# A change to a kernel

A Trainium2 kernel in raw Bass. Each change is traced through the code before it is run; then its result is given, and at the end why.

## The inputs

From the reference program:

~~~python
D_MODEL = 1024
BATCH = 1
SEQ = 1024
DEPTH = 1
POOL_WINDOWS = (2, 4, 8, 16)
N_POOL_GROUPS = len(POOL_WINDOWS)
POOL_WIDTH = D_MODEL
POOL_GROUP = POOL_WIDTH // N_POOL_GROUPS
HEAD_DIM = 64
N_Q_HEADS = D_MODEL // HEAD_DIM
N_KV_HEADS = 2
GQA_GROUP = N_Q_HEADS // N_KV_HEADS
WINDOW = 128
BLOCK = 128
ROPE_DIM = HEAD_DIM // 4
ROPE_THETA = 500000.0
Q_WIDTH = N_Q_HEADS * HEAD_DIM
KV_WIDTH = N_KV_HEADS * HEAD_DIM
D_FF = 2816
CONV_WIDTH = 3
EPS = 1e-6
IN_WIDTH = POOL_WIDTH + Q_WIDTH + 2 * KV_WIDTH + 2 * D_MODEL
DEPTH_2 = 2
CTX_LEN = 256
GRID_W = 64
Q_BLOCK = 128
ROPE_THETA_2 = 10000.0
NORM_EPS = 1e-6
N_MIXERS = 2
GQA_HEADS = 16
GQA_KV_HEADS = 4
GQA_GROUP_2 = GQA_HEADS // GQA_KV_HEADS
GQA_HEAD_DIM = 64
GQA_WIDTH = GQA_HEADS * GQA_HEAD_DIM
GQA_KV_WIDTH = GQA_KV_HEADS * GQA_HEAD_DIM
GQA_IN_COLS = 2 * GQA_KV_WIDTH + 2 * GQA_WIDTH
GQA_CTX_COLS = 2 * GQA_KV_WIDTH
MLA_HEADS = 16
MLA_NOPE = 64
MLA_ROPE = 32
MLA_V = 64
MLA_Q_LORA = 384
def setup_inputs(seed=0):
    out = dict(first_inputs(seed))
    for name, value in second_inputs(seed + 1).items():
        if name != "x":
            out[name + "_2"] = value
    return out
def setup_inputs(seed=0):
    import zlib
    import numpy as np
    out = dict(_drawn_inputs(seed))
    spreads = {}
    factors = {'b_gate': 2.956,
     'q_norm': 8.0,
     'k_norm': 8.0,
     'sinks': 8.0,
     'conv_b': 4.179,
     'ctx_2': 8.0,
     'c_ctx_2': 4.734,
     'l0_b_mod_2': 8.0,
     'l0_norm_2': 8.0,
     'l0_q_norm_2': 8.0,
     'l0_k_norm_2': 8.0,
     'l1_b_mod_2': 8.0,
     'l1_norm_2': 8.0,
     'l1_kv_a_norm_2': 8.0,
     'l1_q_a_norm_2': 8.0,
     'l1_w_q_b_2': 5.495,
     'l1_q_norm_2': 8.0,
     'l1_k_nope_norm_2': 8.0,
     'l1_k_rope_norm_2': 8.0}
    for name, (base, spread) in spreads.items():
        noise = np.random.default_rng([zlib.crc32(name.encode()), seed]).standard_normal(out[name].shape)
        drawn = base * np.exp(spread * noise) if base else spread * noise
        out[name] = __import__('jax').numpy.asarray(drawn.astype(out[name].dtype))
    for name, factor in factors.items():
        out[name] = (out[name] * factor).astype(out[name].dtype)
    return out
~~~

## The kernel

This version passes the check below. Parts that the changes do not touch are left out, as marked.

~~~python
from contextlib import ExitStack
import numpy as np
import concourse.bass as bass
from concourse import mybir
F32 = mybir.dt.float32
R32 = mybir.dt.float32r
I32 = mybir.dt.int32
ALU = mybir.AluOpType
ACT = mybir.ActivationFunctionType
AX = mybir.AxisListType
P = 128
D = 1024
KT = D // P
S = 1024
CTX = 256
N = S + CTX
C = 512
DFF = 2816
FT = DFF // P
# ... lines 20 to 22 left out
PAD = 16
MASKED = -1e30
LN_EXP = "natural_log_exp_and_others"
CHUNKS_X = [(0, C), (C, C)]
CHUNKS_ALL = [(0, C), (C, C), (S, CTX)]
# ... lines 28 to 34 left out
VEC_AT = {}
# ... lines 36 to 58 left out
    def __init__(self, spec, p0, u0):
        self.name, self.array, self.first, self.panels, self.cols, upp = spec
        self.units_of = {"kv": [2, 8], "l0_v": [10, 0], "l1_a": [2, 2, 2, 3, 3, 3], "l1_knv": [0] * 4, "l1_qg": [4, 2] * 8}.get(self.name) or [upp] * self.panels
        self.upp = upp
        self.p0, self.u0 = p0, u0
        self.units = sum(self.units_of)
# ... lines 65 to 76 left out
def mixed_program(nc, A, out):
    ctx = ExitStack()
    with ctx:
        def sem(name):
            return ctx.enter_context(nc.semaphore(name))
        def dram(name, shape):
            return nc.dram_tensor(name, shape, F32, kind="Internal").ap()
        class Scope:
            def __init__(self):
                self.stack = ExitStack()
            def sb(self, name, shape, dt=F32, side="left"):
                return self.stack.enter_context(nc.sbuf_tensor(name, shape, dt, side=side))
# ... lines 89 to 95 left out
        MOD = base.sb("MOD", [P, 48, 2])
        MOD_A = [base.sb(f"MOD_A{l}", [P, KT, 2]) for l in range(2)]
        ident = base.sb("ident", [P, P], R32)
        ident_f = base.sb("ident_f", [P, P])
        ones = base.sb("ones", [P, P], R32)
        blocks = base.sb("blocks", [P, P], R32)
        zero = base.sb("zero", [P, 1])
        PBX = ctx.enter_context(nc.psum_tensor("PBX", [P, 3 * C], F32))
        PB = [PBX[:, b * C:b * C + C] for b in range(3)]
        PMX = ctx.enter_context(nc.psum_tensor("PMX", [P, 3 * C], F32))
        PD = [ctx.enter_context(nc.psum_tensor(f"PD{b}", [P, C], F32)) for b in range(2)]
# ... lines 107 to 125 left out
        def end_phase(eng, name, wait=True):
# ... lines 127 to 130 left out
        def wait_phase(eng, k, on_pe=True):
# ... lines 132 to 134 left out
        def pairs(eng, count, body, peel=False):
# ... lines 136 to 181 left out
        def split_stream(pool, st, norm=None):
# ... lines 183 to 199 left out
        def ring_sp(sp, st, beside=None):
# ... lines 201 to 211 left out
        def project(pe, st, chunks, HH, HL, banks, kt=KT, ready=None, beside=None, first=None, sums=None, tail=None):
# ... lines 213 to 274 left out
        def add_residual(dve, st, chunks, banks, gate=None, beside=None, to=None):
# ... lines 276 to 352 left out
            def __init__(self, name, scope, chunks, gain, shift, HH, HL, src, first=0, kt=KT, dim=D, ring=4):
                self.RING = ring
                self.src, self.first, self.kt, self.dim = src, first, kt, dim
                self.chunks, self.gain, self.shift, self.HH, self.HL = chunks, gain, shift, HH, HL
                self.SQ = [scope.sb(f"{name}_sq{b}", [P, C]) for b in range(self.RING)]
                self.T = [scope.sb(f"{name}_t{b}", [P, C]) for b in range(2)]
                self.RS = [scope.sb(f"{name}_rs{b}", [P, C]) for b in range(2)]
                self.sq, self.acc, self.rs, self.t, self.hi, self.lo = norm_sems
                self.j0, self.c0 = norms_before
                norms_before[0] += len(chunks) * kt
                norms_before[1] += len(chunks)
# ... lines 364 to 432 left out
            def __init__(self, st, chunks, gain, shift, T):
                self.st, self.chunks, self.gain, self.shift = st, chunks, gain, shift
                self.order = [2, 0, 1] if len(chunks) > st.upp else list(range(len(chunks)))
                self.nch = len(chunks)
                self.T = T
                self.sq, self.acc, self.sum, self.rs, self.t, self.hi, self.lo = ahead_sems
                self.j0, self.c0, self.a0 = ahead_before
                ahead_before[0] += KT * len(chunks)
                ahead_before[1] += len(chunks)
                ahead_before[2] += KT * len(chunks) + 1
# ... lines 443 to 520 left out
        HH = h1.sb("h1_hi", [P, KT, S], R32, "right")
        HL = h1.sb("h1_lo", [P, KT, S], R32, "right")
# ... lines 523 to 534 left out
        UP, SA, SB = [pool_scope.sb(f"pool_{x}", [P, PAD + S]) for x in ("u", "sa", "sb")]
# ... lines 536 to 619 left out
            def __init__(self, name, scope):
                def two(what, dt=F32):
                    return [scope.sb(f"{name}_{what}{b}", [P, C], dt) for b in range(2)]
                self.ZG, self.SQ, self.RS = two("zg"), two("sq"), two("rs")
                self.QH, self.QL = two("qh", R32), two("ql", R32)
                self.ZS, self.T1 = scope.sb(f"{name}_zs", [P, C]), scope.sb(f"{name}_t1", [P, C])
# ... lines 626 to 628 left out
            def __init__(self, units, bufs, rows, dim, gain, sums, tables, mask, evacuated=None):
                self.evacuated = unit_evac if evacuated is None else evacuated
                self.b, self.rows, self.dim, self.gain, self.sums = bufs, rows, dim, gain, sums
                self.tables, self.mask = tables, mask
                self.links = 6 if tables else 2
                (self.sq, self.mean, self.rs, self.link, self.split, *self.stored) = head_sems
                self.j0, self.l0 = heads_before
                heads_before[0] += units
                heads_before[1] += units * self.links
# ... lines 638 to 686 left out
        def body_units(st, chunks, per_panel=1):
            return [(s, m, c, o, n) for s in range(2) for m in range(per_panel) for c, (o, n) in enumerate(chunks)]
        def lagged(eng, st, U, begin, finish, finish_first=False, after=None):
# ... lines 690 to 701 left out
        def heads_act(act, hd, st, chunks, banks, per_panel=1):
# ... lines 703 to 711 left out
        def heads_dve(dve, hd, st, chunks, per_panel=1):
# ... lines 713 to 722 left out
        def heads_pe(pe, hd, st, chunks, banks, HH, HL, kt=KT, per_panel=1, width=P, ready=None):
# ... lines 724 to 739 left out
        def heads_sp(sp, hd, st, chunks, stores, per_panel=1):
# ... lines 741 to 752 left out
            def __init__(self, name, scope, width):
                self.width = width
                self.VH = [scope.sb(f"{name}_hi{b}", [P, width], R32) for b in range(2)]
                self.VL = [scope.sb(f"{name}_lo{b}", [P, width], R32) for b in range(2)]
                self.hi, self.stored = sem(f"{name}_hi"), [sem(f"{name}_stored{b}") for b in range(2)]
# ... lines 758 to 877 left out
        B = P
# ... lines 879 to 908 left out
        X = x_scope.sb("X", [P, KT, N], side="right")
# ... lines 910 to 1017 left out
            def bcast(K):
                pe.wait_ge(a1["diag"], K + 1)
                if K:
                    pe.wait_ge(a1["row"], K)
                pe.matmul(swa_BC, ones[:, :], swa_D[K % 2][:, :, :], start=True, stop=True).then_inc(a1["bcast"], 1)
# ... lines 1023 to 1114 left out
            def probs(K):
                m = 2 * B if K % 8 < 7 else B
                act.wait_ge(a1["scores"], K + 1)
                if K >= 2:
                    act.wait_ge(a1["lo"], K - 1)
                s = swa_S[K % 2][:, :].rearrange("p (h s) -> p h s", h=2)[:, :, 0:m]
                act.activation(swa_PF[K % 2][:, :, 0:m], s, ACT.Exp, scale=sc).then_inc(a1["exp"], 1)
                if K >= 3:
                    act.wait_ge(a1["pv"], K - 2)
                act.wait_ge(a1["exp"], K + 1)
                act.activation(swa_PH[K % 4][:, :, 0:m], swa_PF[K % 2][:, :, 0:m], ACT.Copy).then_inc(a1["hi"], 1)
            def rden(f):
                act.wait_ge(a1["den"], f + 1)
                if f:
                    act.wait_ge(a1["fin"], f)
                act.activation(swa_RD[0:64], swa_DN[64:128], ACT.Ln).then_inc(a1["rden"], 1)
                act.wait_ge(a1["rden"], 2 * f + 1)
                act.activation(swa_RD[0:64], swa_RD[0:64], ACT.Exp, scale=-1.0).then_inc(a1["rden"], 1)
# ... lines 1133 to 1179 left out
        def swa_dve(dve):
# ... lines 1181 to 1225 left out
            def final(f):
# ... lines 1227 to 1234 left out
                T = swa_T[:, :, :].rearrange("p t s -> p (t s)")
# ... lines 1236 to 1239 left out
                dve.tensor_tensor(MIX[:, p, tok], MIX[:, p, tok], T, ALU.add).then_inc(a1["fin"], 1)
# ... lines 1241 to 1287 left out
        class MixSplit:
            def __init__(self, name, scope, src, n):
                self.src, self.n = src, n
                self.H = scope.sb(f"{name}_hi", [P, KT, n], R32)
                self.L = scope.sb(f"{name}_lo", [P, KT, n], R32)
                self.hi, self.lo = sem(f"{name}_hi_done"), sem(f"{name}_lo_done")
# ... lines 1294 to 1355 left out
        def ffn_pe(pe):
            for g, (f0, nf) in enumerate(FFN_GROUPS):
                project(pe, STREAM[f"up{g}"], CHUNKS_X, FH, FL, 4, ready=norm2.ready(pe) if g == 0 else None,
                        first="together" if g == 0 else None, sums=lambda c: norm2.pe_sum(pe, c))
# ... lines 1360 to 1378 left out
        def ffn_dve(dve):
            for s in range(2):
                dve.memset(CU[s][:, 0:2], 0.0).then_inc(conv_pad, 1)
            dve.sem_inc(conv_step, CR_CONV)
            dve.sem_inc(hidden, CR_HID)
            for g, (f0, nf) in enumerate(FFN_GROUPS):
                st = STREAM[f"up{g}"]
                with dve.Fori(0, nf) as i:
                    for s in range(2):
                        dve.wait_ge(unit_evac, i * 4 + (EVAC_CREDIT + st.u0 + 2 * s + 2))
                        dve.wait_ge(hidden, i * 3 + (3 * f0 + CR_HID))
                        at, col = VEC_AT["conv_w"], s * FT + f0
# ... lines 1391 to 1393 left out
                        dve.tensor_scalar(y, CU[s][:, 2:2 + S], w(2), VEC[:, bass.ds(i + (VEC_AT["conv_b"] + col), 1)],
                                          ALU.mult, ALU.add).then_inc(conv_step, 1)
                        for j in (1, 0):
                            dve.wait_ge(conv_step, i * 6 + (6 * f0 + CR_CONV + 3 * s + 2 - j))
                            dve.scalar_tensor_tensor(out=y, in0=CU[s][:, j:j + S], scalar=w(j), in1=y,
                                                     op0=ALU.mult, op1=ALU.add).then_inc(conv_step, 1)
# ... lines 1400 to 1402 left out
                    dve.tensor_tensor(h, CY[0][:, :], CY[1][:, :], ALU.mult).then_inc(hidden, 1)
                    dve.wait_ge(hidden, i * 3 + (3 * f0 + CR_HID + 1))
                    dve.tensor_tensor(CY[1][:, :], CY[0][:, :], CY[1][:, :], ALU.mult).then_inc(hidden, 1)
# ... lines 1406 to 1412 left out
        class SiluGates:
            def __init__(self, name, scope, st, chunks, banks):
                self.st, self.chunks, self.banks = st, chunks, banks
                self.U = 2 * len(chunks)
                self.before = st.first // 2 * 16
                self.G = [scope.sb(f"{name}{u}", [P, C]) for u in range(self.U)]
                self.stored = gate_stored
# ... lines 1420 to 1426 left out
            def act(self, act):
                if not self.before:
                    for u in range(self.U):
                        act.sem_inc(self.stored[u], 16)
                with act.Fori(0, self.st.panels // 2) as i:
                    for u in range(self.U):
# ... lines 1433 to 1435 left out
                        act.activation(self.G[u][:, 0:n], BANK[u % self.banks][:, 0:n], ACT.Silu).then_inc(unit_evac, 1)
            def sp(self, sp):
                def body(i, last):
                    load_next(sp, self.st, i, last)
                    for u in range(self.U):
                        s, c = divmod(u, len(self.chunks))
                        o, n = self.chunks[c]
                        sp.wait_ge(unit_evac, i * self.U + (EVAC_CREDIT + self.st.u0 + u + 1))
                        sp.dma_start(gate_d[bass.ds(i * 2 + (self.st.first + s), 1), :, o:o + n].rearrange("o p n -> (o p) n"),
                                     self.G[u][:, 0:n]).then_inc(self.stored[u], 16)
# ... lines 1446 to 1521 stand in the diff
                k %= self.SB
                mine = self.dve_lo(k)
                count = sum(1 for x in range(k + 1) if self.dve_lo(x) == mine)
                n = self.n_dve if mine else self.n_pool
                eng.wait_ge(self.lo_dve if mine else self.lo_pool, i * n + (b * n + count))
            def load_kv(self, sp, q, kv_row):
                K, V = self.K[q], self.V[q]
                kh, kl = kh_d[bass.ds(kv_row, 64), :], kl_d[bass.ds(kv_row, 64), :]
                if self.mla:
                    parts = [(K[0][0:64, :], kh), (K[1][0:64, :], kl)]
                else:
                    parts = [(K[0][0:64, :], kh), (K[0][64:128, :], kl), (K[1][0:64, :], kh)]
# ... lines 1534 to 1537 left out
            def load_q(self, sp, q, h):
                Q, r = self.Q[q], self.dim
                qh, ql = qh_d[bass.ds(h * r, r), 0:self.nq], ql_d[bass.ds(h * r, r), 0:self.nq]
                parts = [(Q[0][0:r, :], qh), (Q[1][0:r, :], ql)] + ([] if self.mla else [(Q[0][64:128, :], qh)])
# ... lines 1542 to 1546 left out
            def const_dve(self, dve, q):
                dve.memset(self.V[q][0][:, :, 64:128].bitcast(F32), 1.0).then_inc(self.const[q], 1)
                dve.memset(self.V[q][1][:, :, 64:128].bitcast(F32), 0.0).then_inc(self.const[q], 1)
                dve.memset(self.K[q][0 if self.mla else 1][self.row:self.row + 1, :].bitcast(F32), 1.0)\
                   .then_inc(self.const[q], 1)
            def sp(self, sp, beside=None):
                if self.mla:
                    self.const_sp(sp, 1)
# ... lines 1555 to 1679 stand in the diff
                def body(i, last):
                    for k in range(self.SB):
                        if not self.dve_lo(k):
# ... lines 1683 to 1731 stand in the diff
        LH = lay0.sb("l0_hi", [P, KT, N], R32)
        LL = lay0.sb("l0_lo", [P, KT, N], R32)
        l0norm.into(LH, LL)
        TAB0 = [lay0.sb(f"l0_table{t}", [P, N]) for t in range(2)]
        tmp = Scope()
        gates0 = SiluGates("l0_gate1", tmp, STREAM["l0_g1"], CHUNKS_ALL, 6)
        tmp.close()
        tables_loaded = sem("tables_loaded")
        tmp = Scope()
# ... lines 1741 to 1745 left out
        tmp = Scope()
# ... lines 1747 to 1773 left out
        NT = N // P
# ... lines 1775 to 1777 left out
        def l0v_pe(pe):
# ... lines 1779 to 1781 left out
            for t in range(NT):
                unit_begin(pe, st.u0 + t, 4)
                tok = slice(t * P, (t + 1) * P)
                for k in range(KT):
                    w = slice(k % 4 * 256, k % 4 * 256 + 256)
# ... lines 1787 to 1789 left out
        def l0v_act(act):
            values0.act(act, STREAM["l0_v"], 1, NT, 0, 4)
        def l0v_dve(dve):
            values0.dve(dve, STREAM["l0_v"], 1, NT, 0, 4)
# ... lines 1794 to 1800 stand in the diff
        mod_w0 = [tmp.sb(f"mod_w0{s}", [P, 1024])[:, :] for s in range(2)]
        cond_s0 = [tmp.sb(f"cond_s0{j}", [P, 1024])[:, :] for j in range(2)]
        split_l0 = MixSplit("mix_l0", tmp, MIX0, N)
        tmp.close()
# ... lines 1805 to 1836 left out
        QAH, QAL = [lora.sb(f"qa_{x}", [P, 3, S], R32) for x in ("hi", "lo")]
# ... lines 1838 to 1855 left out
        tmp = Scope()
        norm_qa = Norm("norm_qa", tmp, CHUNKS_X, lambda k, c: vec("l1_qa_gain", k), no_shift, QAH, QAL, RAW, 0, 3, 3 * P, 2)
        tmp.close()
        tmp = Scope()
# ... lines 1860 to 1863 left out
        tmp = Scope()
# ... lines 1865 to 1876 left out
        mla_first = head_buffers("mla", early1, 0, "mla", S, "right")
# ... lines 1878 to 1991 left out
        def knv_pe(pe):
# ... lines 1993 to 2009 left out
            def key(j):
# ... lines 2011 to 2019 left out
                for k in range(2):
                    at = m * 2 * P + k * P
# ... lines 2022 to 2042 left out
        def knv_act(act):
# ... lines 2044 to 2053 left out
            def scale(j):
# ... lines 2055 to 2146 left out
        def qg_sp(sp):
# ... lines 2148 to 2150 left out
            def body(i, last):
# ... lines 2152 to 2162 left out
                for u in range(4):
                    m, c = divmod(u, 2)
                    o, n = CHUNKS_X[c]
                    at = i * 192 + m * 96
# ... lines 2167 to 2176 left out
        def qg_pe(pe):
# ... lines 2178 to 2181 left out
            def body(i, last):
                def head(u):
# ... lines 2184 to 2188 left out
                    for k in range(3):
                        at = m * 288 + k * 96
# ... lines 2191 to 2234 left out
        def qg_act(act):
            st = STREAM["l1_qg"]
            for c in range(2):
                act.sem_inc(g1_stored[c], 16)
# ... lines 2239 to 2253 left out
        def qg_dve(dve):
            st = STREAM["l1_qg"]
            mla.const_dve(dve, 0)
            def body(i, last):
                for u in range(4):
                    o, n = CHUNKS_X[u % 2]
                    heads_ql.dve_finish(dve, i * 6 + (EVAC_CREDIT + st.u0 + u + 1), i * 4 + u, u % 2, o, n, i * 2 + u // 2)
                    if u >= 2 and not last:
                        split_lo(dve, st, u - 2, i * 2 + u, (576, 1024)[u - 2])
            pairs(dve, 8, body)
        X2 = lat.sb("X2", [P, KT, S], side="right")
# ... lines 2265 to 2271 stand in the diff
        tmp.close()
        mix_last.close()
        def unpark_sp(sp):
            for k in range(KT):
                sp.dma_start(X2[:, k, :], x_d[k]).then_inc(x_unparked, 16)
        out_stored = sem("out_stored")
        def l1_gate(n, c):
            return MOD[:, :, 0:1][:, bass.ds(n + 40, 1), :].rearrange("p o n -> p (o n)")
# ... lines 2280 to 2293 left out
        def _(sp):
# ... lines 2295 to 2338 left out
        def _(act):
# ... lines 2340 to 2381 left out
        def _(dve):
# ... lines 2383 to 2428 left out
        def _(pe):
# ... lines 2430 to 2468 left out
        def _(pool):
# ... lines 2470 to 2489 left out
def _panels(w, width, kt=None):
# ... lines 2491 to 2496 left out
def _axial(rot):
    axis = rot // 2
    inv = np.power(np.float32(10000.0), -np.arange(0, axis, 2, dtype=np.float32) / np.float32(axis)).astype(np.float32)
    row = np.repeat(np.arange(S // 64, dtype=np.float32), 64)
# ... lines 2501 to 2504 left out
    ones, zeros = np.ones((rot, CTX)), np.zeros((rot, CTX))
# ... lines 2506 to 2602 left out
~~~

## The check

Each version is built for the chip and then run in the instruction-level simulator with its race detector on. The run must end, and the outputs must be finite and agree with the reference within bounds. A version can fail by a data race, a semaphore race, a deadlock, NaN or inf, wrong values, a read of memory that it has not written, or a refusal by the build. The simulator fills memory that was never written with NaN and refuses most reads of bytes that still belong to an earlier tile.

## Change 1, to the kernel above

~~~diff
--- before.py
+++ after.py
@@ -1446,76 +1446,86 @@
                 pairs(sp, self.st.panels // 2, body)
                 for u in range(self.U):
                     sp.wait_ge(self.stored[u], self.before + 16 * (self.st.panels // 2 + 1))
-        CR_PV2, CR_SC, CR_B, CR_E, CR_ROW2, CR_R, CR_N, CR_FIN2 = 4, 1, 2, 2, 1, 1, 2, 1
+        CR_SC, CR_N, CR_FIN2 = 1, 3, 1
         def head_buffers(name, scope, q, layout, nq, side="left"):
             kr, qr = ((97, 96), (97, 96)) if layout == "mla" else ((P, 65), (P, 65))
             return ([scope.sb(f"{name}_k{a}{q}", [kr[a], N], R32, side) for a in range(2)],
                     [scope.sb(f"{name}_q{a}{q}", [qr[a], nq], R32, side) for a in range(2)],
                     [scope.sb(f"{name}_v{a}{q}", [P, N // P, P], R32, side) for a in range(2)])
         class Attention:
-            LAG = 3
-            def __init__(self, name, scope, chunks, keys, scale, layout, mix, first):
+            LAG = 4
+            def __init__(self, name, scope, chunks, keys, scale, layout, mix, first, ring):
                 self.name, self.chunks, self.keys, self.scale, self.mix = name, chunks, keys, scale, mix
                 self.mla = layout == "mla"
                 self.row = 96 if self.mla else 64
                 self.K, self.Q, self.V = zip(first, head_buffers(name, scope, 1, layout, chunks[-1][0] + chunks[-1][1]))
                 self.G = scope.sb(f"{name}_gate", [P, chunks[-1][0] + chunks[-1][1]])
-                self.PF = [scope.sb(f"{name}_pf{b}", [P, C]) for b in range(4)]
-                self.PH = [scope.sb(f"{name}_ph{b}", [P, C], R32) for b in range(4)]
-                self.PL = [scope.sb(f"{name}_pl{b}", [P, C], R32) for b in range(4)]
-                self.D = [scope.sb(f"{name}_d{b}", [P, 4, P], R32) for b in range(2)]
-                self.M = [scope.sb(f"{name}_m{b}", [P, 4]) for b in range(2)]
+                self.PF = [scope.sb(f"{name}_pf{b}", [P, C]) for b in range(ring)]
+                self.PH = [scope.sb(f"{name}_ph{b}", [P, C], R32) for b in range(ring)]
+                self.PL = [scope.sb(f"{name}_pl{b}", [P, C], R32) for b in range(ring)]
+                self.M = scope.sb(f"{name}_m", [P, 4, 3])
+                self.NEG = scope.sb(f"{name}_neg", [P, 4, 32])
+                self.ROW = scope.sb(f"{name}_row", [P, C])
                 self.dim = 96 if self.mla else 64
                 self.nq = chunks[-1][0] + chunks[-1][1]
                 self.load_inc = 16 * (6 if self.mla else 8)
                 self.const_n = 3 + (32 if self.mla else 0)
                 self.const = [sem(f"{name}_const{q}") for q in range(2)]
-                self.RD = scope.sb(f"{name}_rd", [64, C])
-                self.T = scope.sb(f"{name}_t", [P, C])
+                self.RD = scope.sb(f"{name}_rd", [P, C])
                 self.loaded = [sem(f"{name}_loaded{q}") for q in range(2)]
                 self.gate_loaded = sem(f"{name}_gate_loaded")
-                (self.max, self.red, self.diag, self.bcast, self.row_done, self.scores, self.exp, self.hi,
+                (self.max, self.red, self.neg, self.turned, self.row_done, self.scores, self.exp, self.hi,
                  self.lo_pool, self.lo_dve, self.pv, self.rden, self.norm, self.fin) = [sem(f"{name}_{x}") for x in (
-                     "max", "red", "diag", "bcast", "row", "scores", "exp", "hi", "lo_pool", "lo_dve", "pv",
+                     "max", "red", "neg", "turned", "row", "scores", "exp", "hi", "lo_pool", "lo_dve", "pv",
                      "rden", "norm", "fin")]
-                self.S = [PB[0], PB[1]]
-                self.BC = PB[2]
-                self.O = [PD[0], PD[1]]
-                self.steps = [(q, c, t, x == 0, x == len(keys[c]) - 1) for q in range(2) for c in range(len(chunks))
-                              for x, t in enumerate(keys[c])]
+                self.S = [PB[0], PB[1], PB[2]] + [PMX[:, 2 * C:3 * C]] * self.mla
+                self.NS, self.NP = len(self.S), len(self.PF)
+                self.O = [PD[0], PD[1], PMX[:, 2 * C:3 * C]][:len(chunks)]
+                self.MX = [PMX[:, 0:C], PMX[:, C:2 * C]]
+                self.groups = [[(t,) for t in keys[c]] if len(keys[c]) > 2 else [tuple(keys[c])]
+                               for c in range(len(chunks))]
+                self.steps = [(q, c, g, x == 0, x == len(self.groups[c]) - 1) for q in range(2)
+                              for c in range(len(chunks)) for x, g in enumerate(self.groups[c])]
                 self.SB = len(self.steps)
                 self.NC = len(chunks)
+                def tile(steps, at, t):
+                    return [(steps[p], at, t, p) for p in range(3)]
                 if self.mla:
-                    plan = [(2 * t, "max", (0, 1), t) for t in range(4)] + [(8, "bcast", (0, 1), 0)]
-                    plan += [(10 + 2 * t, "max", (1, 0), t) for t in range(4)] + [(18, "bcast", (1, 0), 0)]
+                    plan = [u for t in range(1, 4) for u in tile((2 * t - 2, 2 * t - 1, 2 * t - 1), (0, 1), t)]
+                    plan += [u for t in range(4) for u in tile((10 + 2 * t, 11 + 2 * t, 11 + 2 * t), (1, 0), t)]
+                    plan += tile((18, 19, 19), (1, 1), 0)
                 else:
-                    plan = [(2 * t, "max", (0, 1), t) for t in range(4)] + [(8, "bcast", (0, 1), 0)]
-                    plan += [(8 + 2 * t, "max", (0, 2), t) for t in range(2)] + [(12, "bcast", (0, 2), 0)]
-                    plan += [(12 + 2 * t, "max", (1, 0), t) for t in range(4)] + [(21, "bcast", (1, 0), 0)]
+                    plan = [u for t in range(1, 4) for u in tile((2 * t - 2, 2 * t - 1, 2 * t - 1), (0, 1), t)]
+                    plan += [(7 + t, (0, 2), t, 0) for t in range(2)]
+                    plan += [u for t in range(4) for u in tile((11 + 2 * t, 12 + 2 * t, 12 + 2 * t), (1, 0), t)]
+                    plan += tile((19, 20, 20), (1, 1), 0)
                 self.plan = plan
-                self.NT = sum(1 for p in plan if p[1] == "max")
+                self.NU = len(plan)
+                self.FIRST = 15
                 self.dve_lo = lambda k: k % (self.SB // 2) % 10 in (3, 8)
                 self.n_dve = sum(1 for k in range(self.SB) if self.dve_lo(k))
                 self.n_pool = self.SB - self.n_dve
             def tasks(self, k, last):
                 q, kk = divmod(k, self.SB // 2)
-                res, n_tile, n_group = [], 0, 0
-                for step, kind, (dh, c), t in self.plan:
+                res = []
+                for n, (step, (dh, c), t, part) in enumerate(self.plan):
                     if step == kk and not (last and q == 1 and dh):
-                        res.append((kind, (q + dh) % 2, c, t, 1 + q * self.NC + n_group, 4 + q * self.NT + n_tile, dh + q == 2))
-                    if kind == "max":
-                        n_tile += 1
-                    else:
-                        n_group += 1
+                        group = (q + dh) * self.NC + c
+                        res.append(((q + dh) % 2, c, t, part, group, self.FIRST + q * self.NU + n, dh + q == 2))
                 return res
-            def run(self, eng, step, finish):
-                for k in range(self.LAG):
+            def part_keys(self, c, part):
+                lo, hi = self.keys[c][0] * P, (self.keys[c][-1] + 1) * P
+                return lo + part * C, min(lo + part * C + C, hi)
+            def last_part(self, c, t, part):
+                return t == self.chunks[c][1] // P - 1 and self.part_keys(c, part)[1] == (self.keys[c][-1] + 1) * P
+            def run(self, eng, step, finish, lag=LAG):
+                for k in range(lag):
                     step(0, k, False)
                 def body(i, last):
-                    for k in range(self.LAG, self.SB + self.LAG):
+                    for k in range(lag, self.SB + lag):
                         if k < self.SB or not last:
                             step(i + k // self.SB, k % self.SB, last)
-                        finish(i, k - self.LAG)
+                        finish(i, k - lag)
                 pairs(eng, HEADS // 2, body)
             def wait_lo(self, eng, i, k):
                 b = 0 if k < 0 else 1
@@ -1555,125 +1565,103 @@
                 def kv_row(i, odd):
                     return i * 128 + 64 * odd if self.mla else ((i + odd // 2) >> 1) * 64
                 def body(i, last):
-                    sp.wait_ge(self.pv, i * self.SB + CR_PV2)
+                    sp.wait_ge(self.pv, i * self.SB + self.NP)
                     self.load_kv(sp, 1, kv_row(i, 1))
                     self.load_q(sp, 1, i * 2 + 1)
                     sp.wait_ge(self.fin, i * (2 * self.NC) + CR_FIN2)
                     sp.dma_start(self.G[:, :], gate_d[bass.ds(i, 1), :, 0:self.nq].rearrange("o p n -> (o p) n"))\
                       .then_inc(self.gate_loaded, 16)
                     if not last:
-                        sp.wait_ge(self.pv, i * self.SB + (CR_PV2 + self.SB // 2))
+                        sp.wait_ge(self.pv, i * self.SB + (self.NP + self.SB // 2))
                         self.load_kv(sp, 0, kv_row(i + 1, 0))
                         self.load_q(sp, 0, i * 2 + 2)
                     if beside is not None and isinstance(i, int) and i == 0:
                         beside()
                 pairs(sp, HEADS // 2, body, peel=beside is not None)
             def pe(self, pe):
-                pe.sem_inc(self.pv, CR_PV2)
+                pe.sem_inc(self.pv, self.NP)
                 pe.sem_inc(self.scores, CR_SC)
-                pe.sem_inc(self.bcast, CR_B)
                 pe.wait_ge(self.const[0], self.const_n)
                 SB, NC = self.SB, self.NC
                 mr = self.dim if self.mla else P
-                def maxima(i, q, c, t, tile, first_of_head, head, MX=PMX, free=CR_R):
-                    if first_of_head and q == 1:
+                def maxima(i, q, c, t, part, unit, new_head, head, MX=self.MX):
+                    if new_head and q == 1:
                         pe.wait_ge(self.const[1], self.const_n)
-                    if first_of_head:
+                    if new_head:
                         pe.wait_ge(self.loaded[q], head * self.load_inc + self.load_inc)
-                    pe.wait_ge(self.red, i * (2 * self.NT) + (tile + free))
+                    if unit >= len(MX):
+                        pe.wait_ge(self.red, i * (2 * self.NU) + (unit - len(MX) + 1))
                     o = self.chunks[c][0] + t * P
-                    kt = self.keys[c]
-                    lo_, hi_ = kt[0] * P, (kt[-1] + 1) * P
-                    for s in range(lo_, hi_, C):
-                        e = min(s + C, hi_)
-                        mm = pe.matmul(MX[:, s - lo_:e - lo_], self.Q[q][0][0:mr, o:o + P], self.K[q][0][0:mr, s:e],
-                                       start=True, stop=True)
-                    mm.then_inc(self.max, 1)
-                def bcast(i, c, g):
-                    n = self.chunks[c][1]
-                    pe.wait_ge(self.diag, i * (2 * NC) + (g + 1))
-                    pe.wait_ge(self.row_done, i * (2 * NC) + (g + CR_ROW2))
-                    pe.matmul(self.BC[:, 0:n], ones[:, :], self.D[g % 2][:, 0:n // P, :], start=True, stop=True)\
-                      .then_inc(self.bcast, 1)
+                    lo, hi = self.part_keys(c, part)
+                    pe.matmul(MX[unit % len(MX)][:, 0:hi - lo], self.Q[q][0][0:mr, o:o + P], self.K[q][0][0:mr, lo:hi],
+                              start=True, stop=True).then_inc(self.max, 1)
                 def scores(i, k):
-                    q, c, t, first, _ = self.steps[k]
+                    q, c, tiles, first, _ = self.steps[k]
                     o, n = self.chunks[c]
                     if first:
-                        pe.wait_ge(self.row_done, i * (2 * NC) + (q * NC + c + CR_ROW2 + 1))
-                    pe.wait_ge(self.exp, i * SB + (k - 2 + CR_E + 1))
-                    s = self.S[k % 2][:, 0:n]
-                    keys = slice(t * P, (t + 1) * P)
+                        pe.wait_ge(self.row_done, i * (2 * NC) + (q * NC + c + 1))
+                    pe.wait_ge(self.exp, i * SB + (k + 1))
                     K, Q = self.K[q], self.Q[q]
-                    if self.mla:
-                        pe.matmul(s, K[0][0:97, keys], Q[0][0:97, o:o + n], start=True, stop=False)
-                        pe.matmul(s, K[0][0:96, keys], Q[1][:, o:o + n], start=False, stop=False)
-                        mm = pe.matmul(s, K[1][:, keys], Q[0][0:96, o:o + n], start=False, stop=True)
-                    else:
-                        pe.matmul(s, K[0][:, keys], Q[0][:, o:o + n], start=True, stop=False)
-                        mm = pe.matmul(s, K[1][:, keys], Q[1][:, o:o + n], start=False, stop=True)
+                    for j, t in enumerate(tiles):
+                        s = self.S[k % self.NS][:, j * n:j * n + n]
+                        keys = slice(t * P, (t + 1) * P)
+                        if self.mla:
+                            pe.matmul(s, K[0][0:97, keys], Q[0][0:97, o:o + n], start=True, stop=False)
+                            pe.matmul(s, K[0][0:96, keys], Q[1][:, o:o + n], start=False, stop=False)
+                            mm = pe.matmul(s, K[1][:, keys], Q[0][0:96, o:o + n], start=False, stop=True)
+                        else:
+                            pe.matmul(s, K[0][:, keys], Q[0][:, o:o + n], start=True, stop=False)
+                            mm = pe.matmul(s, K[1][:, keys], Q[1][0:65, o:o + n], start=False, stop=True)
                     mm.then_inc(self.scores, 1)
                 def values(i, k):
-                    q, c, t, first, last_ = self.steps[k]
+                    q, c, tiles, first, last_ = self.steps[k]
                     n = self.chunks[c][1]
                     self.wait_lo(pe, i, k)
                     if first:
-                        pe.wait_ge(self.norm, i * (2 * NC) + (q * NC + c - 2 + CR_N + 1))
-                    o = self.O[(q * NC + c) % 2][:, 0:n]
-                    ph, pl = self.PH[k % 4][:, 0:n], self.PL[k % 4][:, 0:n]
-                    pe.matmul(o, self.V[q][0][:, t, :], ph, start=first, stop=False)
-                    pe.matmul(o, self.V[q][1][:, t, :], ph, start=False, stop=False)
-                    pe.matmul(o, self.V[q][0][:, t, :], pl, start=False, stop=last_).then_inc(self.pv, 1)
+                        pe.wait_ge(self.norm, i * (2 * NC) + (q * NC + c - NC + CR_N + 1))
+                    o = self.O[c][:, 0:n]
+                    for j, t in enumerate(tiles):
+                        ph, pl = [X[k % self.NP][:, j * n:j * n + n] for X in (self.PH, self.PL)]
+                        pe.matmul(o, self.V[q][0][:, t, :], ph, start=first and j == 0, stop=False)
+                        pe.matmul(o, self.V[q][1][:, t, :], ph, start=False, stop=False)
+                        mm = pe.matmul(o, self.V[q][0][:, t, :], pl, start=False, stop=last_ and j == len(tiles) - 1)
+                    mm.then_inc(self.pv, 1)
                 for t in range(4):
-                    maxima(0, 0, 0, t, t, t == 0, 0, (PMX, PBX)[t % 2], CR_R - min(t, 1))
-                bcast(0, 0, 0)
+                    for p in range(3):
+                        maxima(0, 0, 0, t, p, 3 * t + p, t == 0 and p == 0, 0, self.MX + self.S)
+                for p in range(3):
+                    maxima(0, 0, 1, 0, p, 12 + p, False, 0)
                 def step(i, k, last):
-                    for kind, q, c, t, g, tile, over in self.tasks(k, last):
-                        if kind == "max":
-                            maxima(i, q, c, t, tile, c == 0 and t == 0, i + 1 if over else i)
-                        else:
-                            bcast(i, c, g)
+                    for q, c, t, part, group, unit, over in self.tasks(k, last):
+                        maxima(i, q, c, t, part, unit, c == 0 and t == 0 and part == 0, i + 1 if over else i)
                     scores(i, k)
                 self.run(pe, step, values)
             def act(self, act):
-                act.sem_inc(self.exp, CR_E)
-                act.sem_inc(self.row_done, CR_ROW2)
+                act.sem_inc(self.exp, self.NS)
                 act.preload_act_table_set(LN_EXP)
                 SB, NC = self.SB, self.NC
-                def row(i, q, c, g):
-                    o, n = self.chunks[c]
-                    r = self.row
-                    dst = self.Q[q][0 if self.mla else 1][r:r + 1, o:o + n]
-                    act.wait_ge(self.bcast, i * (2 * NC) + (g + CR_B + 1))
-                    act.activation(dst, self.BC[r:r + 1, 0:n], ACT.Copy).then_inc(self.row_done, 1)
                 def probs(i, k):
-                    n = self.chunks[self.steps[k][1]][1]
                     act.wait_ge(self.scores, i * SB + (k + CR_SC + 1))
-                    self.wait_lo(act, i, k - 4)
-                    act.activation(self.PF[k % 4][:, 0:n], self.S[k % 2][:, 0:n], ACT.Exp, scale=self.scale)\
+                    self.wait_lo(act, i, k - self.NP)
+                    act.activation(self.PF[k % self.NP][:, :], self.S[k % self.NS][:, :], ACT.Exp, scale=self.scale)\
                        .then_inc(self.exp, 1)
-                    act.wait_ge(self.pv, i * SB + (k - 4 + CR_PV2 + 1))
-                    act.wait_ge(self.exp, i * SB + (k + CR_E + 1))
-                    act.activation(self.PH[k % 4][:, 0:n], self.PF[k % 4][:, 0:n], ACT.Copy).then_inc(self.hi, 1)
+                    act.wait_ge(self.pv, i * SB + (k + 1))
+                    act.wait_ge(self.exp, i * SB + (k + self.NS + 1))
+                    act.activation(self.PH[k % self.NP][:, :], self.PF[k % self.NP][:, :], ACT.Copy).then_inc(self.hi, 1)
                 def rden(i, k):
                     q, c = self.steps[k][:2]
                     n = self.chunks[c][1]
                     x = q * NC + c
-                    act.wait_ge(self.pv, i * SB + (k + CR_PV2 + 1))
-                    act.wait_ge(self.norm, i * (2 * NC) + (x + CR_N))
-                    act.activation(self.RD[:, 0:n], self.O[x % 2][64:128, 0:n], ACT.Ln).then_inc(self.rden, 1)
+                    rd = self.RD[64 * (x % 2):64 * (x % 2) + 64, 0:n]
+                    act.wait_ge(self.pv, i * SB + (k + self.NP + 1))
+                    act.wait_ge(self.norm, i * (2 * NC) + (x - 2 + CR_N + 1))
+                    act.activation(rd, self.O[c][64:128, 0:n], ACT.Ln).then_inc(self.rden, 1)
                     act.wait_ge(self.rden, i * (4 * NC) + (2 * x + 1))
-                    act.activation(self.RD[:, 0:n], self.RD[:, 0:n], ACT.Exp, scale=-1.0).then_inc(self.rden, 1)
-                row(0, 0, 0, 0)
-                def step(i, k, last):
-                    for kind, q, c, t, g, tile, over in self.tasks(k, last):
-                        if kind == "bcast":
-                            row(i, q, c, g)
-                    probs(i, k)
-                self.run(act, step, lambda i, k: rden(i, k) if self.steps[k][4] else None)
+                    act.activation(rd, rd, ACT.Exp, scale=-1.0).then_inc(self.rden, 1)
+                self.run(act, lambda i, k, last: probs(i, k), lambda i, k: rden(i, k) if self.steps[k][4] else None)
             def low(self, eng, i, k):
-                n = self.chunks[self.steps[k][1]][1]
                 eng.wait_ge(self.hi, i * self.SB + (k + 1))
-                eng.tensor_tensor(self.PL[k % 4][:, 0:n], self.PF[k % 4][:, 0:n], self.PH[k % 4][:, 0:n].bitcast(F32),
+                eng.tensor_tensor(self.PL[k % self.NP][:, :], self.PF[k % self.NP][:, :], self.PH[k % self.NP][:, :].bitcast(F32),
                                   ALU.subtract).then_inc(self.lo_dve if self.dve_lo(k) else self.lo_pool, 1)
             def pool(self, pool):
                 pool.sem_inc(self.lo_pool, self.n_pool)
@@ -1683,49 +1671,59 @@
                             self.low(pool, i, k)
                 pairs(pool, HEADS // 2, body)
             def dve(self, dve):
-                SB, NC, R = self.SB, self.NC, 2 * self.NT
+                SB, NC, R = self.SB, self.NC, 2 * self.NU
                 dve.sem_inc(self.lo_dve, self.n_dve)
-                dve.sem_inc(self.red, CR_R)
                 dve.sem_inc(self.norm, CR_N)
                 dve.sem_inc(self.fin, CR_FIN2)
-                def maxima(i, c, t, g, tile, MX=PMX):
-                    w = len(self.keys[c]) * P
-                    dve.wait_ge(self.max, i * R + (tile + 1))
-                    dve.tensor_reduce(self.M[g % 2][:, t:t + 1], MX[:, 0:w], AX.X, ALU.max, negate=True)\
-                       .then_inc(self.red, 1)
-                def diag(i, c, g, tile):
-                    m = self.chunks[c][1] // P
-                    dve.wait_ge(self.red, i * R + (tile + CR_R + 1))
-                    dve.wait_ge(self.bcast, i * (2 * NC) + (g - 2 + CR_B + 1))
-                    dve.tensor_tensor(self.D[g % 2][:, 0:m, :], ident_f[:, :].unsqueeze(1).to_broadcast([P, m, P]),
-                                      self.M[g % 2][:, 0:m].unsqueeze(2).to_broadcast([P, m, P]), ALU.mult)\
-                       .then_inc(self.diag, 1)
+                dve.memset(self.NEG[:, :, :], 0.0).then_inc(self.neg, 1)
+                def maxima(i, c, t, part, g, unit, MX=self.MX):
+                    lo, hi = self.part_keys(c, part)
+                    dve.wait_ge(self.max, i * R + (unit + 1))
+                    dve.tensor_reduce(self.M[:, t, part:part + 1], MX[unit % len(MX)][:, 0:hi - lo], AX.X, ALU.max)                       .then_inc(self.red, 1)
+                def row(i, q, c, g, unit):
+                    o, n = self.chunks[c]
+                    m = n // P
+                    r = self.row
+                    M, NEG = self.M, self.NEG
+                    dve.wait_ge(self.red, i * R + (unit + 1))
+                    dve.wait_ge(self.neg, 1)
+                    parts = 1 if len(self.keys[c]) == 2 else 3
+                    dve.tensor_reduce(NEG[:, 0:m, 0], M[:, 0:m, 0:parts], AX.X, ALU.max, negate=True).then_inc(self.neg, 1)
+                    dve.wait_ge(self.neg, i * (2 * NC) + (g + 2))
+                    blocks = self.ROW[r:r + 32, 0:n].rearrange("r (t b p) -> r t b p", t=m, p=32)
+                    if g:
+                        dve.wait_ge(self.row_done, i * (2 * NC) + g)
+                    for b in range(4):
+                        dve.transpose(blocks[:, :, b, :], NEG[32 * b:32 * b + 32, 0:m, :]).then_inc(self.turned, 1)
+                    dve.wait_ge(self.turned, i * (8 * NC) + 4 * (g + 1))
+                    dve.tensor_copy(self.Q[q][0 if self.mla else 1][r:r + 1, o:o + n], self.ROW[r:r + 1, 0:n])                       .then_inc(self.row_done, 1)
                 def final(i, k):
                     q, c = self.steps[k][:2]
                     o, n = self.chunks[c]
                     x = q * NC + c
                     h = slice(64 * q, 64 * q + 64)
                     dve.wait_ge(self.rden, i * (4 * NC) + (2 * x + 2))
-                    dve.wait_ge(self.fin, i * (2 * NC) + (x + CR_FIN2))
-                    dve.tensor_tensor(self.T[h, 0:n], self.O[x % 2][0:64, 0:n], self.RD[:, 0:n], ALU.mult)\
+                    m = self.mix[h, bass.ds(i, 1), o:o + n].rearrange("p o n -> p (o n)")
+                    dve.tensor_tensor(m, self.O[c][0:64, 0:n], self.RD[64 * (x % 2):64 * (x % 2) + 64, 0:n], ALU.mult)\
                        .then_inc(self.norm, 1)
                     dve.wait_ge(self.norm, i * (2 * NC) + (x + CR_N + 1))
                     dve.wait_ge(self.gate_loaded, i * 16 + 16)
-                    m = self.mix[h, bass.ds(i, 1), o:o + n].rearrange("p o n -> p (o n)")
-                    dve.tensor_tensor(m, self.T[h, 0:n], self.G[h, o:o + n], ALU.mult).then_inc(self.fin, 1)
+                    dve.tensor_tensor(m, m, self.G[h, o:o + n], ALU.mult).then_inc(self.fin, 1)
                 for t in range(4):
-                    maxima(0, 0, t, 0, t, (PMX, PBX)[t % 2])
-                diag(0, 0, 0, 3)
+                    for p in range(3):
+                        maxima(0, 0, t, p, 0, 3 * t + p, self.MX + self.S)
+                row(0, 0, 0, 0, 11)
+                for p in range(3):
+                    maxima(0, 1, 0, p, 1, 12 + p)
                 self.const_dve(dve, 1)
                 def step(i, k, last):
-                    for kind, q, c, t, g, tile, over in self.tasks(k, last):
-                        if kind == "max":
-                            maxima(i, c, t, g, tile)
-                            if t == self.chunks[c][1] // P - 1:
-                                diag(i, c, g, tile)
+                    for q, c, t, part, g, unit, over in self.tasks(k, last):
+                        maxima(i, c, t, part, g, unit)
+                        if self.last_part(c, t, part):
+                            row(i, q, c, g, unit)
                     if k and self.dve_lo(k - 1):
                         self.low(dve, i, k - 1)
-                self.run(dve, step, lambda i, k: final(i, k) if self.steps[k][4] else None)
+                self.run(dve, step, lambda i, k: final(i, k) if self.steps[k][4] else None, lag=self.LAG + 2)
         early0 = Scope()
         gqa_first = head_buffers("gqa", early0, 0, "gqa", N)
         lay0 = Scope()
@@ -1794,7 +1792,7 @@
         mix0 = Scope()
         MIX0 = mix0.sb("MIX0", [P, KT, N], side="right")
         tmp = Scope()
-        gqa = Attention("gqa", tmp, CHUNKS_ALL, (range(NT), range(NT), range(S // P, NT)), 64 ** -0.5, "gqa", MIX0, gqa_first)
+        gqa = Attention("gqa", tmp, CHUNKS_ALL, (range(NT), range(NT), range(S // P, NT)), 64 ** -0.5, "gqa", MIX0, gqa_first, 6)
         tmp.close()
         early0.close()
         tmp = Scope()
@@ -2265,7 +2263,7 @@
         mix_last = Scope()
         MIX1 = mix_last.sb("MIX1", [P, KT, S])
         tmp = Scope()
-        mla = Attention("mla", tmp, CHUNKS_X, (range(NT), range(NT)), 96 ** -0.5, "mla", MIX1, mla_first)
+        mla = Attention("mla", tmp, CHUNKS_X, (range(NT), range(NT)), 96 ** -0.5, "mla", MIX1, mla_first, 5)
         tmp.close()
         tmp = Scope()
         split_l1 = MixSplit("mix_l1", tmp, MIX1, S)
~~~

### Trace

1. Hunks in order.
 - Constants: the `CR_PV2`, `CR_B`, `CR_E`, `CR_ROW2` and `CR_R` credits go; `CR_N` becomes 3; `LAG` becomes 4.
 - `__init__`: `PF`/`PH`/`PL` rings of 6 (gqa) or 5 (mla). `D` and `T` go. `M` is now [P,4,3]; `NEG` and `ROW` are new; `RD` has 128 partitions. Semaphores `neg` and `turned` replace `diag` and `bcast`.
 - Banks: `S` is PB0..2 (mla adds the third PMX bank), `O` is PD0, PD1 and for gqa the third PMX bank, `MX` is PMX banks 0 and 1.
 - `plan`, `tasks` and `run` are rebuilt on single-bank units; DVE gets lag 6.
 - `sp`, `pe`, `act`, `low` and `dve`: new counts. The row is made on DVE by 32x32 transposes, and `final` goes through `mix`.
 - Calls: ring sizes 6 and 5.

2. Unit counts. gqa: 9 + 2 + 12 + 3 = 26 = NU. One head needs 12 + 12 + 2 = 26. mla: 9 + 12 + 3 = 24 = 12 + 12. The prologue issues 12 + 3 = 15 = `FIRST`. Plan steps never decrease (gqa 0,1,1,2,3,3,4,5,5,7,8,11,12,12...20,20), so unit numbers rise in issue order. gqa has 10 + 10 + 1 = 21 steps a head, mla 20, so every step exists. 2*NU is 52 or 48, both even, so `unit % 2` holds across iterations.

3. Does a maxima matmul overwrite a bank still being reduced? The prologue ring is 5 banks (gqa) or 6 (mla). Unit 12 goes to PMX0 and waits `red >= 11`. For gqa the last user of that bank was unit 10, now reduced. Unit 13 waits `red >= 12`, covering unit 11. Unit 15 waits `red >= 14`, covering unit 13. In iteration i the wait is `i*52 + unit - 1`, always unit-2 reduced. The first `scores` writes PB0 only after `row_done >= 1`, which follows `red >= 12`; the prologue's use of the PB banks is over.

4. Score ring. `exp` starts at NS. `scores(k)` waits `exp >= i*SB + k + 1`, which is step k-NS. SB is 42 and 40; 42%3, 40%4, 42%6 and 40%5 are all 0, so no ring slips at the iteration edge. For gqa step 20 the group is two tiles of 256 columns, both in one bank. The second `start=True` clears bits, not data, by the Trainium skill's PSUM page, and the first tile has already reached `stop`. All 512 columns are therefore written before the full-width Exp.

5. P rings. `probs(k)` waits for low of k-NP before writing PF, and `pv >= i*SB+k+1` with credit NP, so values(k-NP), before PH. `low` follows `hi(k)`, which follows that pv wait, so PL is free too. With k-NP negative, `wait_lo` asks `i*n + count`, met by the credit in trip 0 and by trip i-1 later.

6. Output banks. `values` on first waits `norm >= x - NC + 4`. gqa x=3 needs 4, that is norm of x=0. mla x=2 needs 4, x=0. Ln reads O before norm, so it is covered. `rden` waits `norm >= x+2`: x=2 needs norm of x=0, which frees its half of RD; 2*NC is even, so halves alternate across iterations. ACT's Ln waits `pv >= k+NP+1`, the chunk's own last step.

7. DVE row. The reduce into `NEG[:, 0:m, 0]` waits `red >= unit+1` and the memset's `neg >= 1`. The next wait, `neg >= g+2`, counts the memset plus g+1 reduces, so the transposes see finished data. Could maxima of the next group overwrite M under the reduce? That `neg` wait stands before them in the DVE stream. Is M shared between groups at once? Group (1,0) ends at step 18 in gqa; (1,1) tile 0 starts at step 19. For mla it is 17 and 18. They do not overlap.

8. ROW. Each transpose takes NEG[32b:32b+32, m, 32]; block t sends column 0 to row r at 128t + 32b + p, which is query order. r is 64 or 96, so r+32 is at most 128. The other 31 columns come from the memset. The old row is protected by `row_done >= g`; the copy waits `turned >= 4(g+1)`, with 8*NC per iteration. g = 0 appears only in the prologue, since the next iteration's group is 2*NC. The Trainium skill gives DVE a transpose in 32x32 SBUF blocks; it does not say whether a strided 3-D operand is accepted, which leaves some build risk.

9. Row write against readers of Q. The copy writes partition 96 (mla) of Q[0] or 64 (gqa) of Q[1]. Maxima read Q[0][0:96] in mla, and only Q[0] in gqa: disjoint bytes. Earlier scores on that head buffer precede the reload, which waits for their `pv`, and the maxima wait on `loaded`; DVE waits on `max`.

10. `final`. The first product has one PSUM and one SBUF input, so RD at partition 64 against O at 0 makes no pair of SBUF inputs in different quadrants. The second has `m` and `G`, both starting at 64q. `norm >= x+4` orders the read of `m`; `gate_loaded` orders G. SP refills G only after `fin >= i*2*NC + 1`, all products of the previous iteration.

11. Deadlock? DVE at step k needs PE maxima k, hi(k-1) and rden(k-6). ACT issues rden(k-6) after probs(k-2), and its pv comes at PE step k-2. PE values(k-4) needs DVE low at step k-3. mla probs(k) needs pv(k-5), at PE step k-1. Loads for q=1 need pv of the previous iteration, issued by PE at step 3; maxima need them at step 10 or 11. G's load needs fin, done by DVE step 5; its first use is at step 14 or 15. No cycle appears.

12. Space. gqa: +12 KiB rings, -4 D, -2 T, +2 ROW, +0.5 NEG: about +8.5 KiB. mla: about +2.5 KiB. The stream pool and other resident scopes are left out, so no total can be formed. Users of the removed constants outside the diff are not visible.

13. Weighing. Every ring, credit and group count closes. The riskiest new access is the DVE-built row, closed by the `neg`, `turned` and `row_done` waits. What remains is build risk: the transpose operand form and gqa's added space. The forecast is a pass.

Verdict before the run: it passes the check (chance of passing: 77 in 100).

### Result

The version passed the check. It also gave the right result on a Trainium2 chip.

## Why change 1 passed

A near version failed with a data race:

~~~text
RaceCondition: Single-core race (core 0)
WRITE(gqa_pf0) without proper synchronization with prior op READ(gqa_pf0) which is Pool instruction #392, but this WRITE is only synchronized with Pool instructions through #391.
Prior Instruction I-23811 :  PL TensorTensor wait:S[gqa_hi]>=R[Pool_tmp_23808] out=[dt.float32r@gqa_pl0_set:[[512, 128], [1, 512]]] in=[dt.float32@gqa_pf0_set:[[512, 128], [1, 512]], dt.float32@gqa_ph0_set:[[512, 128], [1, 512]]] op=AluOpType.subtract  update:S[gqa_lo_pool]++1
[cut]
~~~

From that version to this one (the hunks that bear on the fault; 9 others are left out):

~~~diff
--- before.py
+++ after.py
@@ -1454,6 +1454,6 @@
                     [scope.sb(f"{name}_v{a}{q}", [P, N // P, P], R32, side) for a in range(2)])
         class Attention:
-            LAG = 3
-            def __init__(self, name, scope, chunks, keys, scale, layout, mix, first):
+            LAG = 4
+            def __init__(self, name, scope, chunks, keys, scale, layout, mix, first, ring):
                 self.name, self.chunks, self.keys, self.scale, self.mix = name, chunks, keys, scale, mix
                 self.mla = layout == "mla"
@@ -1461,9 +1461,9 @@
                 self.K, self.Q, self.V = zip(first, head_buffers(name, scope, 1, layout, chunks[-1][0] + chunks[-1][1]))
                 self.G = scope.sb(f"{name}_gate", [P, chunks[-1][0] + chunks[-1][1]])
-                self.PF = [scope.sb(f"{name}_pf{b}", [P, C]) for b in range(4)]
-                self.PH = [scope.sb(f"{name}_ph{b}", [P, C], R32) for b in range(4)]
-                self.PL = [scope.sb(f"{name}_pl{b}", [P, C], R32) for b in range(4)]
-                self.M = [scope.sb(f"{name}_m{b}", [P, 4, 3]) for b in range(2)]
-                self.NEG = [scope.sb(f"{name}_neg{b}", [P, 4, 32]) for b in range(2)]
+                self.PF = [scope.sb(f"{name}_pf{b}", [P, C]) for b in range(ring)]
+                self.PH = [scope.sb(f"{name}_ph{b}", [P, C], R32) for b in range(ring)]
+                self.PL = [scope.sb(f"{name}_pl{b}", [P, C], R32) for b in range(ring)]
+                self.M = scope.sb(f"{name}_m", [P, 4, 3])
+                self.NEG = scope.sb(f"{name}_neg", [P, 4, 32])
                 self.ROW = scope.sb(f"{name}_row", [P, C])
                 self.dim = 96 if self.mla else 64
@@ -1480,7 +1479,8 @@
                      "max", "red", "neg", "turned", "row", "scores", "exp", "hi", "lo_pool", "lo_dve", "pv",
                      "rden", "norm", "fin")]
-                self.S = [PB[0], PB[1], PB[2]]
+                self.S = [PB[0], PB[1], PB[2]] + [PMX[:, 2 * C:3 * C]] * self.mla
+                self.NS, self.NP = len(self.S), len(self.PF)
                 self.O = [PD[0], PD[1], PMX[:, 2 * C:3 * C]][:len(chunks)]
-                self.MX = [PMX[:, b * C:b * C + C] for b in range(5 - len(chunks))]
+                self.MX = [PMX[:, 0:C], PMX[:, C:2 * C]]
                 self.groups = [[(t,) for t in keys[c]] if len(keys[c]) > 2 else [tuple(keys[c])]
                                for c in range(len(chunks))]
@@ -1622,5 +1622,5 @@
                     o = self.O[c][:, 0:n]
                     for j, t in enumerate(tiles):
-                        ph, pl = [X[k % 4][:, j * n:j * n + n] for X in (self.PH, self.PL)]
+                        ph, pl = [X[k % self.NP][:, j * n:j * n + n] for X in (self.PH, self.PL)]
                         pe.matmul(o, self.V[q][0][:, t, :], ph, start=first and j == 0, stop=False)
                         pe.matmul(o, self.V[q][1][:, t, :], ph, start=False, stop=False)
@@ -1638,21 +1638,21 @@
                 self.run(pe, step, values)
             def act(self, act):
-                act.sem_inc(self.exp, CR_E)
+                act.sem_inc(self.exp, self.NS)
                 act.preload_act_table_set(LN_EXP)
                 SB, NC = self.SB, self.NC
                 def probs(i, k):
                     act.wait_ge(self.scores, i * SB + (k + CR_SC + 1))
-                    self.wait_lo(act, i, k - 4)
-                    act.activation(self.PF[k % 4][:, :], self.S[k % 3][:, :], ACT.Exp, scale=self.scale)\
+                    self.wait_lo(act, i, k - self.NP)
+                    act.activation(self.PF[k % self.NP][:, :], self.S[k % self.NS][:, :], ACT.Exp, scale=self.scale)\
                        .then_inc(self.exp, 1)
-                    act.wait_ge(self.pv, i * SB + (k - 4 + CR_PV2 + 1))
-                    act.wait_ge(self.exp, i * SB + (k + CR_E + 1))
-                    act.activation(self.PH[k % 4][:, :], self.PF[k % 4][:, :], ACT.Copy).then_inc(self.hi, 1)
+                    act.wait_ge(self.pv, i * SB + (k + 1))
+                    act.wait_ge(self.exp, i * SB + (k + self.NS + 1))
+                    act.activation(self.PH[k % self.NP][:, :], self.PF[k % self.NP][:, :], ACT.Copy).then_inc(self.hi, 1)
                 def rden(i, k):
                     q, c = self.steps[k][:2]
                     n = self.chunks[c][1]
                     x = q * NC + c
-                    rd = self.RD[x % 2][:, 0:n]
-                    act.wait_ge(self.pv, i * SB + (k + CR_PV2 + 1))
+                    rd = self.RD[64 * (x % 2):64 * (x % 2) + 64, 0:n]
+                    act.wait_ge(self.pv, i * SB + (k + self.NP + 1))
                     act.wait_ge(self.norm, i * (2 * NC) + (x - 2 + CR_N + 1))
                     act.activation(rd, self.O[c][64:128, 0:n], ACT.Ln).then_inc(self.rden, 1)
@@ -1662,5 +1662,5 @@
             def low(self, eng, i, k):
                 eng.wait_ge(self.hi, i * self.SB + (k + 1))
-                eng.tensor_tensor(self.PL[k % 4][:, :], self.PF[k % 4][:, :], self.PH[k % 4][:, :].bitcast(F32),
+                eng.tensor_tensor(self.PL[k % self.NP][:, :], self.PF[k % self.NP][:, :], self.PH[k % self.NP][:, :].bitcast(F32),
                                   ALU.subtract).then_inc(self.lo_dve if self.dve_lo(k) else self.lo_pool, 1)
             def pool(self, pool):
@@ -1793,5 +1793,5 @@
         MIX0 = mix0.sb("MIX0", [P, KT, N], side="right")
         tmp = Scope()
-        gqa = Attention("gqa", tmp, CHUNKS_ALL, (range(NT), range(NT), range(S // P, NT)), 64 ** -0.5, "gqa", MIX0, gqa_first)
+        gqa = Attention("gqa", tmp, CHUNKS_ALL, (range(NT), range(NT), range(S // P, NT)), 64 ** -0.5, "gqa", MIX0, gqa_first, 6)
         tmp.close()
         early0.close()
~~~

The weak place is the edge between two iterations of `run`. A slot is `k % self.NP` with k restarting at 0, but the guard `self.wait_lo(act, i, k - self.NP)` counts steps back across the edge. The two agree only if the ring length divides SB. Grouping the two-tile chunk makes gqa's SB 42 (it was 44, which 4 divides). The call's ring of 6 divides 42, so slot 0 at step 0 was last used by step 36, exactly the step waited for.

The near version had rings of 4, and 42 % 4 = 2. At step 0 of the next iteration `self.wait_lo(act, i, k - 4)` waited for step 38, but `PF[0]` was last read at step 40. `dve_lo` gives 39 to DVE and 38 and 40 to Pool, so the two are neighbouring Pool subtractions: likely the message's #391 and #392 on `gqa_pf0`. The message prints no k; the code supplies it.

The rule, from code and message: an unordered overwrite of bytes still being read is a race. On a chip ACT could overwrite PF under Pool's read; not run.

The near version's mla score ring of 3 slips too (40 % 3 = 1; not run). `self.NS` of 4 cures that here.

The trace in hindsight. Steps 4 and 5 decided it: 42%3, 40%4, 42%6 and 40%5 are all 0, and probs waits for low of k-NP. That is the real protection. One false detail is in step 11: G's "first use is at step 14 or 15"; chunk 0 ends at step 9 in both layouts and DVE's lag is 6, so it is 15. The deadlock argument stands. The pass settles the doubts left open in steps 8 and 12: the transpose operand form and gqa's added 8.5 KiB were accepted. Step 12 rested partly on scopes left out.

To carry over. When a change alters the number of steps per iteration or a ring's length, and slots are indexed by a step number that restarts each iteration, check that every ring length divides the step count, in each layout that uses the class.
